# A change to a kernel

A Trainium2 kernel in raw Bass. Each change is traced through the code before it is run; then its result is given, and at the end why.

## The inputs

From the reference program:

~~~python
D_MODEL = 1024
BATCH = 1
SEQ = 512
DEPTH = 1
CHUNK = 64
QBLK = 128
MEM_LEN = 256
EPS = 1e-6
POOL_WIDTH = D_MODEL // 4
POOL_GROUPS = 4
POOL_GDIM = POOL_WIDTH // POOL_GROUPS
POOL_WINDOWS = (2, 4, 8, 16)
RWKV_WIDTH = D_MODEL // 4
RWKV_HEAD = 64
RWKV_HEADS = RWKV_WIDTH // RWKV_HEAD
D_DECAY_LORA = 64
D_AAA_LORA = 64
D_GATE_LORA = 128
RWKV_COLS = 3 * RWKV_WIDTH + D_DECAY_LORA + D_AAA_LORA + D_GATE_LORA
RWKV_SPLITS = tuple(int(i) for i in np.cumsum(
    [RWKV_WIDTH, RWKV_WIDTH, RWKV_WIDTH, D_DECAY_LORA, D_AAA_LORA]))
RWKV_GN_EPS = 64e-5
DIFF_WIDTH = D_MODEL // 2
DIFF_HEADS = 4
DIFF_VDIM = DIFF_WIDTH // DIFF_HEADS
DIFF_QK = DIFF_VDIM // 2
DIFF_COLS = 3 * DIFF_WIDTH
P_IN = POOL_WIDTH + RWKV_COLS + DIFF_COLS
XA_HEADS = 4
XA_HEAD = D_MODEL // XA_HEADS
D_FF = 2816
CONV_W = 3
F32 = jnp.float32
SGU_CHUNK = 128
SGU_GROUPS = 4
SGU_GROUP_DIM = 128
SGU_WIDTH = SGU_GROUPS * SGU_GROUP_DIM
N_HEADS = 8
HEAD_DIM = 64
IDX_HEADS = 8
IDX_DIM = 64
def setup_inputs(seed=0):
    out = dict(first_inputs(seed))
    for name, value in second_inputs(seed + 1).items():
        if name != "x":
            out[name + "_2"] = value
    for name, value in third_inputs(seed + 2).items():
        if name != "x":
            out[name + "_3"] = value
    return out
def setup_inputs(seed=0):
    import zlib
    import numpy as np
    out = dict(_drawn_inputs(seed))
    spreads = {}
    factors = {'xa_norm_g': 4.752, 'mem_norm_g': 3.297, 'xa_q_norm': 3.771, 'xa_k_norm': 4.059}
    for name, (base, spread) in spreads.items():
        noise = np.random.default_rng([zlib.crc32(name.encode()), seed]).standard_normal(out[name].shape)
        drawn = base * np.exp(spread * noise) if base else spread * noise
        out[name] = __import__('jax').numpy.asarray(drawn.astype(out[name].dtype))
    for name, factor in factors.items():
        out[name] = (out[name] * factor).astype(out[name].dtype)
    return out
~~~

## The kernel

This version passes the check below. Parts that the changes do not touch are left out, as marked.

~~~python
from contextlib import ExitStack, contextmanager
import math
import numpy as np
import concourse.bass as bass
from concourse import mybir
F32 = mybir.dt.float32
F32R = mybir.dt.float32r
ALU = mybir.AluOpType
ACT = mybir.ActivationFunctionType
AX = mybir.AxisListType.X
P = 128
D = 1024
KT = D // P
S = 512
# ... lines 15 to 20 left out
CH = 64
NCH = S // CH
HD = 64
# ... lines 24 to 56 left out
def shape_constants():
# ... lines 58 to 61 left out
    half = HD // 2
# ... lines 63 to 91 left out
    inv = np.float32(10000.0) ** (-np.arange(0, HD, 2, dtype=np.float32) / np.float32(HD))
# ... lines 93 to 102 left out
class Slabs:
# ... lines 104 to 124 left out
    def split_lo(self, eng, n):
        eng.wait_ge(self.hi_ready, n + 1)
        eng.tensor_tensor(self.lo[:, n % PARTS, :], self.ring[:, n % SLOTS, :], self.hi[:, n % PARTS, :].bitcast(F32),
                                     ALU.subtract).then_inc(self.lo_ready, 1)
    def hi_upto(self, act, n):
        while self.hi_next <= min(n, self.total - 1):
            self.split_hi(act, self.hi_next)
            self.hi_next += 1
# ... lines 133 to 136 left out
        at = slice(j * D // of, (j + 1) * D // of)
# ... lines 138 to 144 left out
        at = slice(j * D // of, (j + 1) * D // of)
# ... lines 146 to 170 left out
    def __init__(self, K, ctx, steps, rows, shape, norm=None, parts=ROW_PARTS, at=None, split=0, late=None):
        self.parts, self.split, self.late = parts, split, late
        self.norm, self.tiles = norm, shape[0] if len(shape) > 1 else 1
        self.nc, self.slabs, self.rows, self.steps, self.n0 = K.nc, K.slabs, rows, steps, K.slabs.n
# ... lines 175 to 235 left out
    nc.tensor.matmul(to, lhsT[0], rhs[0], start=start, stop=False)
    nc.tensor.matmul(to, lhsT[0], rhs[1], start=False, stop=False)
    return nc.tensor.matmul(to, lhsT[1], rhs[0], start=False, stop=stop)
def exact_hi(nc, to, lhsT, rhs, start):
    nc.tensor.matmul(to, lhsT[0], rhs[0], start=start, stop=False)
    nc.tensor.matmul(to, lhsT[1], rhs[0], start=False, stop=False)
def warm(K, bank, count, cols=512):
    for _ in range(count):
# ... lines 244 to 246 left out
        self.eng, self.sem, self.n = eng, sem, 0
# ... lines 248 to 254 left out
        self.ps = ctx.enter_context(nc.psum_tensor("ps", [P, 8, 512], F32))
        self.slabs = Slabs(nc, ctx, stream, total)
# ... lines 257 to 269 left out
    def sem(self, name):
        self.count += 1
        self.in_use.append(self.nc.alloc_semaphore(name=f"{name}_{self.count}"))
        return self.in_use[-1]
# ... lines 274 to 290 left out
    def buf(self, ctx, name, shape, dtype=F32):
        self.count += 1
        return ctx.enter_context(self.nc.sbuf_tensor(f"{name}_{self.count}", shape, dtype))
# ... lines 294 to 314 left out
    arrived, set_up = K.sem("inputs_arrived"), K.sem("eps_set")
# ... lines 316 to 337 left out
    def __init__(self, K, ctx, src, dst, gain, cols, arrived=None):
        self.arrived = arrived
        self.K, self.src, self.dst, self.gain, (self.lo, self.hi) = K, src, dst, gain, cols
# ... lines 341 to 347 left out
        self.lots = [(P, 0, full)] + ([(self.n % P, full, full + 1)] if self.n % P else [])
    def scalar(self, act):
        K, nc = self.K, self.K.nc
# ... lines 351 to 358 left out
        K, nc = self.K, self.K.nc
# ... lines 360 to 369 left out
        K, nc = self.K, self.K.nc
# ... lines 371 to 386 left out
def norm_stage(K, src, dst, gain, cols, transfers=None):
# ... lines 388 to 405 left out
def residual_norm(K, ctx, gain, cols, arrived=None):
    return Norm(K, ctx, lambda k: K.h[:, k, :], lambda k: K.xn[:, k, :], gain, cols, arrived)
class Group:
    def __init__(self, feed, banks, first, steps, filled, filled_before=0, joint=False):
        self.feed, self.banks, self.first, self.steps, self.filled, self.joint = feed, banks, first, steps, filled, joint
        self.before = filled_before
# ... lines 412 to 453 left out
        to, lhsT, rhs = K.ps[:, b, 0:cols], cut(feed.slab(i), b * P, (b + 1) * P), feed.acts(i)
# ... lines 455 to 460 left out
class Rows:
    def __init__(self, K, ctx, gain, n, scale=None, known=False, arrived=None, src=None, like=None, apart=False, at=OPERAND_AT):
        self.K, self.n, self.arrived, self.bias = K, n, arrived, K.eps_col
        self.src = src or (lambda k: K.h[:, k, 0:n])
# ... lines 465 to 469 left out
        self.apart = apart
# ... lines 471 to 474 left out
        self.lots = [(P, 0, full)] + ([(n % P, full, full + 1)] if n % P else [])
# ... lines 476 to 481 left out
        K = self.K
        self.gain, self.split, self.known, self.before = gain, split, known, None
# ... lines 484 to 487 left out
        self.split, self.before = True, before
# ... lines 489 to 498 left out
    def split_lo(self, dve, k):
        dve.wait_ge(self.hi_ready, k + 1)
        self.K.nc.vector.scalar_tensor_tensor(out=self.lo[:, k], in0=self.shaped(self.src(k)), scalar=self.K.vec(self.gain, k),
                                              in1=self.hi[:, k].bitcast(F32), op0=ALU.mult, op1=ALU.subtract).then_inc(self.lo_ready, 1)
# ... lines 503 to 514 left out
        K = self.K
# ... lines 516 to 520 left out
        K = self.K
# ... lines 522 to 529 left out
        K = self.K
# ... lines 531 to 536 left out
        K = self.K
# ... lines 538 to 540 left out
class CarriedRows(Rows):
# ... lines 542 to 551 left out
    def split_lo(self, dve, k):
        dve.wait_ge(self.hi_ready, k + 1)
        self.K.nc.vector.scalar_tensor_tensor(out=self.lo[:, k, META:T3], in0=self.h[:, k, 0:S], scalar=self.gains.both[:, k:k + 1],
                                              in1=self.hi[:, k, META:T3].bitcast(F32), op0=ALU.mult, op1=ALU.subtract).then_inc(self.lo_ready, 1)
# ... lines 556 to 581 left out
        self.K, self.ins, self.meta = K, ins, K.xn[:, :, 0:META]
# ... lines 583 to 586 left out
        K, nc = self.K, self.K.nc
        last = K.vec_all("norm_f_g_2")
# ... lines 589 to 597 left out
        self.K, self.h, self.to, self.rows, self.factor = K, K.h, K.xn, rows, factor
# ... lines 599 to 648 left out
    def __init__(self, K, rows, name, tiles, banks, behind=0, early=False, first=0):
        self.K, self.nc, self.slabs, self.rows, self.tiles, self.count = K, K.nc, K.slabs, rows, tiles, tiles + behind
# ... lines 651 to 671 left out
        rows, at, part = self.rows, self.tile(i), self.slabs.parts(self.n0 + i)
# ... lines 673 to 684 left out
        rows, at, part = self.rows, self.tile(i), self.slabs.parts(self.n0 + i)
# ... lines 686 to 691 left out
    def product(self, pe, i, at=None, beside=None):
# ... lines 693 to 701 left out
        slabs, rows, n = self.slabs, self.rows, self.n0 + i
        at = self.tile(i) if at is None else at
# ... lines 704 to 727 left out
    def token_major(self, pe, i, j, banks, filled, beside=None):
        n, last = self.n0 + i, KT // 2 - 1
# ... lines 730 to 742 left out
        rows, slabs = self.rows, self.slabs
# ... lines 744 to 764 left out
        rows, slabs = self.rows, self.slabs
# ... lines 766 to 785 left out
    def __init__(self, K, ctx, name, rows, ups, downs, parts=None):
# ... lines 787 to 790 left out
        self.hid_hi_ready, self.hid_lo_ready, self.filled = (K.sem(f"{name}_{x}") for x in ("hid_hi_ready", "hid_lo_ready", "filled"))
# ... lines 792 to 799 left out
        slabs, rows, nc = self.slabs, self.rows, self.nc
# ... lines 801 to 876 left out
        self.K, self.then = K, then
        self.filled, self.added = K.sem("out_filled"), K.sem("h_added")
# ... lines 879 to 905 left out
        K, feed, then = self.K, self.feed, self.then
# ... lines 907 to 917 left out
        self.K, self.minus_lambda, self.ins = K, minus_lambda, ins
# ... lines 919 to 921 left out
        self.prod = K.buf(ctx, "lambda_products", [P, HD])
        self.arrived, self.summed, self.exped = (K.sem(n) for n in ("lambda_arrived", "lambda_summed", "lambda_exped"))
# ... lines 924 to 941 left out
        self.K, self.u, self.y, self.ins, self.w = K, pool_u, y, ins, w
# ... lines 943 to 946 left out
        self.arrived, self.chain = K.sem("pool_arrived"), K.sem("pool_chain")
    def start_product(self):
        self.filled = self.K.sem("pool_filled")
# ... lines 950 to 973 left out
        K = self.K
# ... lines 975 to 977 left out
        K = self.K
# ... lines 979 to 982 left out
def front_1_stage(K, y, pool_u, z, V, diff_qk, diff_v, dist, minus_lambda, pooled, ins):
    nc = K.nc
    POOL, QK, DV, TILES = 8, 10, 18, 22
    TANH, KK, RK, NORM = 5, 8, 12, 13
# ... lines 987 to 991 left out
    zm = z[:, :, 1:1 + S]
# ... lines 993 to 997 left out
    with ExitStack() as local:
# ... lines 999 to 1013 left out
        with K.stage() as block:
# ... lines 1015 to 1130 left out
            def _(dve):
# ... lines 1132 to 1140 left out
                for i in range(TILES):
# ... lines 1142 to 1186 left out
                    if i == KK + 5:
                        dve.wait_ge(decays, 2)
                        dve.wait_ge(b_ready, 1)
                        nc.vector.scalar_tensor_tensor(out=a_t[:], in0=kk[:], scalar=-1.0, in1=p_before, op0=ALU.mult, op1=ALU.mult)
                        nc.vector.tensor_copy(p_end[:], p_now[:].rearrange("p t (c i) -> p t c i", i=CH)[:, :, :, CH - 1]).then_inc(weighed, 1)
                        lam.vector(dve, link)
            @block.gpsimd
            def _(pool):
# ... lines 1195 to 1204 left out
                nc.gpsimd.tensor_tensor(b_t[:], kk[:], iclr[:], ALU.mult).then_inc(b_ready, 1)
# ... lines 1206 to 1208 left out
                pool.wait_ge(b_ready, 1)
                nc.gpsimd.tensor_tensor(b_t[:], b_t[:], p_inv, ALU.mult).then_inc(k_ready, 1)
                pool.wait_ge(weighed, 1)
# ... lines 1212 to 1228 left out
def token_tiles_stage(K, jobs, rows, tiles):
    nc = K.nc
    ready, drained = K.sem("turned"), K.sem("turned_out")
    lots = [(src, place, t, min(4, tiles - t)) for src, place in jobs for t in range(0, tiles, 4)]
# ... lines 1233 to 1248 left out
BASE, SQUARE = 16, 32
class LowerBlocks:
    def __init__(self, K, groups, sets, lower, inverse, part, wide, sides, amat, invT, unit):
        self.K, self.nc, self.groups, self.sets = K, K.nc, groups, sets
        self.lower, self.inverse, self.part, self.wide, self.sides = lower, inverse, part, wide, sides
        self.amat, self.invT, self.unit = amat, invT, unit
        self.per = SQUARE // 2
    def windows(self, flat, g, n):
        at = flat[g * SQUARE:(g + 1) * SQUARE, n * self.per * self.unit + g * SQUARE:]
# ... lines 1258 to 1260 left out
    def side(self, e, rows):
        return self.sides[0:rows, e:e + 1]
    def take(self, link):
        nc, rows = self.nc, self.groups * SQUARE
        for n in range(self.sets):
            for g in range(self.groups):
                last = nc.vector.transpose(self.turned(g, n), self.windows(self.amat, g, n))
                if (n, g) != (self.sets - 1, self.groups - 1):
                    last.then_inc(link.sem, 1)
                    link.n += 1
        link(last)
        link(nc.vector.tensor_scalar(self.lower, self.wide[:, :, :, BASE:SQUARE], self.side(1, rows), None, ALU.mult))
        link(nc.vector.scalar_tensor_tensor(out=self.lower, in0=self.wide[:, :, :, 0:BASE], scalar=self.side(0, rows), in1=self.lower, op0=ALU.mult, op1=ALU.add))
# ... lines 1274 to 1283 left out
    def place(self, link, placed):
        nc, rows = self.nc, self.groups * SQUARE
        for e in range(2):
            link(nc.vector.tensor_scalar(self.wide[:, :, :, e * BASE:(e + 1) * BASE], self.inverse.rearrange("p n s r -> p n r s"), self.side(e, rows), None, ALU.mult))
        for n in range(self.sets):
            for g in range(self.groups):
                last = nc.vector.transpose(self.windows(self.invT, g, n), self.turned(g, n))
            last.then_inc(placed, 1)
# ... lines 1292 to 1296 left out
def rwkv_chunk_stage(K, V, tok, out, state, mem_rows, ins):
    nc = K.nc
    (_, a_t, b_t, k_t, r_t, _, _) = V
    (a_tok, v_tok) = tok
    (x1, x2, rbk) = out
    rb, rk = rbk[0:CH], rbk[CH:P]
    PAIRS, LOTS = 2, 4
    with ExitStack() as local:
        masks_in = K.buf(local, "rwkv_masks", [P, 3 * CH + 2])
        spare = K.xn[:].rearrange("p k t -> p (k t)")
        amat, a_blocks = (spare[:, n * PAIRS * NCH * P:(n + 1) * PAIRS * NCH * P].rearrange("p (q c i) -> p q c i", q=PAIRS, c=NCH) for n in range(2))
        invT, b_blocks = (K.buf(local, n, [P, PAIRS, NCH, P]) for n in ("rwkv_invT", "rwkv_b_blocks"))
        r_blocks = K.at("rwkv_r_blocks", [P, PAIRS, NCH, P], mem_rows.lo_at)
        lower, inverse, part, wide = (K.buf(local, f"rwkv_lower_{n}", [P, 1, *shape]) for n, shape in (
# ... lines 1311 to 1327 stand in the diff
            return K.ps[:, 4 * q + b, :].rearrange("p (c i) -> p c i", i=CH)
        def pair(q, b):
            return K.ps[0:CH, 4 * q + b:4 * q + b + 2, :].rearrange("p b (c i) -> p (b c) i", i=P)
        def blocks(t, q, o):
            return t[half[o], q, :, half[o]]
        def vectors(t, q, o):
            return t[half[o], q, :].rearrange("p (c i) -> p c i", i=CH)
        def of(t, lot, rows=slice(0, P)):
            n = NCH // 2
            return t[rows, lot // 2, lot % 2 * n:(lot % 2 + 1) * n]
        def z_bank(lot, rows=P):
            return K.ps[0:rows, 4 * (lot // 2) + lot % 2, 0:NCH // 2 * CH].rearrange("p (c i) -> p c i", i=CH)
        def t_bank(lot, rows=P, width=P):
            return K.ps[0:rows, 4 * (lot // 2) + 2 + lot % 2, 0:NCH // 2 * width].rearrange("p (c i) -> p c i", i=width)
        def upper(x):
            return x.rearrange("p (g e i) -> p g e i", e=2, i=BASE)[:, :, 1, :]
        def head_bank(q, b):
            return K.ps[0:SQUARE, 4 * q + b, 0:NCH * SQUARE].rearrange("p (c i) -> p c i", i=SQUARE)
        def head_part(t, q, o):
            return t[0:SQUARE, q, :, o * SQUARE:(o + 1) * SQUARE]
        with K.stage() as block:
            @block.sync
            def _(sp):
                sp.dma_start(masks_in[:], ins["c_levels_r"]).then_inc(arrived, 16)
                for q in range(PAIRS):
                    sp.wait_ge(filled[q], RB + 1)
                mem_rows.load(sp, ins)
            @block.gpsimd
            def _(pool):
                nc.gpsimd.memset(b_blocks[:, 1], 0.0).then_inc(b_zeroed, 1)
                nc.gpsimd.memset(a_blocks, 0.0).then_inc(zeroed, 1)
                nc.gpsimd.memset(r_blocks[:], 0.0).then_inc(zeroed, 1)
                base.clear(nc.gpsimd, unit_set)
                pool.wait_ge(unit_set, 1)
                base.unit_diagonal(nc.gpsimd, unit_set)
                nc.gpsimd.memset(invT[:], 0.0).then_inc(zeroed, 1)
                pool.wait_ge(zeroed, 3)
                pool.wait_ge(arrived, 16)
                for q in range(PAIRS):
                    pool.wait_ge(raw_out[q], 2)
                    for o in range(2):
                        nc.gpsimd.tensor_tensor(akT[:, q, o], akT[:, q, o], mask(1, half[1]), ALU.mult).then_inc(ak_masked, 1)
                pool.wait_ge(placed, 1)
                for q in range(PAIRS):
                    pool.wait_ge(raw_out[q], 6)
                    for o in range(2):
                        nc.gpsimd.tensor_tensor(rk[:, 2 * q + o], rk[:, 2 * q + o], mask(2, half[1]), ALU.mult).then_inc(rb_masked, 1)
                pool.wait_ge(ak_masked, 2 * PAIRS)
                pool.wait_ge(rb_masked, 2 * PAIRS)
# ... lines 1377 to 1382 left out
            def _(pe):
                def products(q, b, tokens, heads):
                    for c in range(NCH):
                        last = nc.tensor.matmul(pair(q, b)[:, c, :], tokens[:, q, c * CH:(c + 1) * CH], heads[:, q, c, :], start=True, stop=True)
                    last.then_inc(filled[q], 1)
                warm(K, 0, 4)
                for q in range(PAIRS):
                    pe.wait_ge(b_ready, 2 * (q + 1))
                    products(q, 0, a_t, b_blocks)
                for q in range(PAIRS):
                    pe.wait_ge(a_ready, 2 * (q + 1))
                    products(q, 2, k_t, a_blocks)
                for q in range(PAIRS):
                    pe.wait_ge(r_ready, 2 * (q + 1))
                    pe.wait_ge(drained[q], 2)
                    products(q, 0, b_t, r_blocks)
                for q in range(PAIRS):
                    pe.wait_ge(raw_out[q], 2)
                    products(q, 2, k_t, r_blocks)
# ... lines 1402 to 1416 stand in the diff
                    for c in range(NCH // 2):
                        last = nc.tensor.transpose(t_bank(lot)[:, c, :], of(invT, lot)[:, c, :], K.ident)
                    last.then_inc(turned[lot], 1)
                for lot in range(LOTS):
                    pe.wait_ge(z_out[lot], 1)
                    pe.wait_ge(inv_out[lot], 1)
                    for c in range(NCH // 2):
                        last = nc.tensor.matmul(z_bank(lot)[:, c, :], of(inv, lot)[:, c, :], of(prod, lot)[:, c, :], start=True, stop=True)
                    last.then_inc(d_filled[lot], 1)
                for q in range(PAIRS):
                    for lot in (2 * q, 2 * q + 1):
                        pe.wait_ge(d_added[lot], P // SQUARE)
                    for c in range(NCH):
                        for o in range(2):
                            at = o * CH
                            last = nc.tensor.matmul(head_bank(q, o)[:, c, :], amat[half[o], q, c, at:at + SQUARE], invT[half[o], q, c, at + SQUARE:at + CH], start=True, stop=True)
                            if c == NCH - 1:
                                last.then_inc(zh_filled, 1)
                    for c in range(NCH):
                        for o in range(2):
                            rows = slice(o * CH, o * CH + SQUARE)
                            last = nc.tensor.transpose(head_bank(q, 2 + o)[:, c, :], invT[rows, q, c, rows], K.ident[rows, rows])
                            if c == NCH - 1:
                                last.then_inc(turned_h, 1)
                for h in range(2 * PAIRS):
                    q, o = divmod(h, 2)
                    pe.wait_ge(zh_out, h + 1)
                    pe.wait_ge(invh_out, h + 1)
# ... lines 1445 to 1458 stand in the diff
                link = Chain(dve, chain)
                nc.vector.memset(b_blocks[:, 0], 0.0).then_inc(b_zeroed, 1)
                nc.vector.memset(amat, 0.0).then_inc(a_zeroed, 1)
                dve.wait_ge(a_zeroed, 1)
                dve.wait_ge(arrived, 16)
                for q in range(PAIRS):
                    dve.wait_ge(filled[q], AMAT + 1)
                    for o in range(2):
                        nc.vector.tensor_tensor(blocks(amat, q, o), pair(q, 0)[:, :, half[o]], mask(0), ALU.mult).then_inc(drained[q], 1)
                for q in range(PAIRS):
                    dve.wait_ge(drained[q], 2)
                base.take(link)
                dve.wait_ge(unit_set, 2)
# ... lines 1472 to 1477 stand in the diff
                    for g in range(P // SQUARE):
                        rows = slice(g * SQUARE, g * SQUARE + BASE)
                        at = of(invT, lot, rows)[:, :, g * SQUARE + BASE:(g + 1) * SQUARE]
                        nc.vector.tensor_tensor(at, z_bank(lot)[rows, :, g * BASE:(g + 1) * BASE], at, ALU.add).then_inc(d_added[lot], 1)
# ... lines 1482 to 1492 stand in the diff
                    act.wait_ge(zero, count)
                    for q in range(PAIRS):
                        for o in range(2):
                            nc.scalar.activation(blocks(to, q, o), vectors(src, q, o), ACT.Copy).then_inc(ready, 1)
                def copy(n, b, to):
                    for q in range(PAIRS):
                        act.wait_ge(filled[q], n + 1)
                        for o in range(2):
                            nc.scalar.activation(to(q, o), pair(q, b)[:, :, half[o]], ACT.Copy).then_inc(raw_out[q], 1)
                place(b_blocks, b_t, b_ready, b_zeroed, 2)
                place(a_blocks, a_t, a_ready, zeroed, 1)
                copy(AK, 2, lambda q, o: akT[:, q, o])
# ... lines 1505 to 1513 stand in the diff
                    act.wait_ge(z_filled[lot], 1)
                    nc.scalar.activation(of(prod, lot), z_bank(lot), ACT.Copy).then_inc(z_out[lot], 1)
                    act.wait_ge(turned[lot], 1)
                    nc.scalar.activation(of(inv, lot), t_bank(lot), ACT.Copy).then_inc(inv_out[lot], 1)
                for h in range(2 * PAIRS):
                    q, o = divmod(h, 2)
                    act.wait_ge(zh_filled, h + 1)
# ... lines 1521 to 1539 stand in the diff
        at, words = K.next_at(), KT * MEM
        self.hi_at = at + (OPERAND_AT - at) % BOUNDARY
        self.lo_at = self.hi_at + 4 * words
        self.hi, self.lo = (laid(x, [KT, MEM], MEM) for x in K.spaces(ctx, "mem_normed", OPERAND_AT, words))
        self.squares, self.total, self.scale = squares, spare[:, 0:MEM], spare[:, MEM:2 * MEM]
        self.rstd = K.buf(ctx, "mem_rstd", [P, 2])
        self.tiles, self.lots = [(0, P), (P, MEM)], [(P, 0, 2)]
        self.arrived = [a for a in (K.sem("mem_arrived_first"), K.sem("mem_arrived_rest")) for _ in range(KT // 2)]
# ... lines 1548 to 1566 left out
class Memory:
# ... lines 1568 to 1575 left out
    def bank(self, j):
        return 7 - j % 2
    def product(self, pe, j):
# ... lines 1579 to 1588 left out
        else:
            half, step = divmod(j - KT, 4)
            if step == 0:
                pe.wait_ge(self.v_out if half else self.k_out, 2 if half else KT)
# ... lines 1593 to 1600 left out
    def take_key(self, dve, j):
# ... lines 1602 to 1605 left out
        K.nc.vector.tensor_tensor(self.k[:, j, :], K.ps[:, self.bank(j), 0:MEM], self.rows.scale, ALU.mult).then_inc(self.k_out, 1)
    def take_values(self, act, half):
        K = self.K
        for t in range(2):
            if t:
                act.wait_ge(K.slabs.used, self.n0 + KT + 4 * half + 4)
            else:
                act.wait_ge(self.half_filled, half + 1)
            K.nc.scalar.activation(self.v[:, t, half * 512:(half + 1) * 512], K.ps[:, 6 + t, :], ACT.Copy, scale=self.rows.rstd[:, t:t + 1]).then_inc(self.v_out, 1)
class RecurrentNorm:
# ... lines 1616 to 1619 left out
    def begin(self):
        self.mean_filled, self.centred, self.var_filled, self.rooted, self.inverted, self.chain, self.even_done, self.odd_done = (self.K.sem(f"rwkv_{n}") for n in (
            "mean_filled", "centred", "var_filled", "rooted", "inverted", "norm_chain", "even_done", "odd_done"))
    def bank(self, t):
        return self.K.ps[:, 6 + t, :]
    def means(self, pe):
        for t in range(2):
            self.K.nc.tensor.matmul(self.bank(t), self.K.blk, self.yraw[:, t, :], start=True, stop=True).then_inc(self.mean_filled, 1)
    def variances(self, pe):
        for t in range(2):
            pe.wait_ge(self.centred, t + 1)
            self.K.nc.tensor.matmul(self.bank(t), self.K.blk, self.var[:, t, :], start=True, stop=True).then_inc(self.var_filled, 1)
    def free(self, pe):
        pe.wait_ge(self.rooted, 2)
    def roots(self, act):
        for t in range(2):
            act.wait_ge(self.var_filled, t + 1)
            self.K.nc.scalar.activation(self.var[:, t, :], self.bank(t), ACT.Sqrt, bias=self.K.gn_eps_col, scale=1.0 / HD).then_inc(self.rooted, 1)
# ... lines 1638 to 1665 left out
class RecurrentOut:
# ... lines 1667 to 1675 left out
    def tensor(self, pe):
# ... lines 1677 to 1696 left out
        for b in range(KT):
            for j in range(KT - 2, KT):
# ... lines 1699 to 1701 left out
                elif j == KT - 1:
                    mm.then_inc(group.filled, 1)
# ... lines 1704 to 1723 left out
def rwkv_scan_stage(K, V, tok, mats, y, state, memory, norm):
# ... lines 1725 to 1728 left out
    PAIRS = 2
    with ExitStack() as local:
# ... lines 1731 to 1733 left out
        u_filled, u_ready, s_filled, s_ready, y_filled, y_out, chain = (K.sem(n) for n in (
            "u_filled", "u_ready", "s_filled", "s_ready", "y_filled", "y_out", "scan_chain"))
        gain_chain = K.sem("rwkv_gain_chain")
        half = [slice(o * HD, (o + 1) * HD) for o in range(2)]
# ... lines 1738 to 1740 left out
        with K.stage() as block:
# ... lines 1742 to 1786 left out
            def _(dve):
                link = Chain(dve, chain)
                for c in range(NCH):
                    dve.wait_ge(u_filled, c + 1)
                    grid = K.ps[0:CH, c % 2, 0:4 * HD].rearrange("p (h i) -> p h i", i=HD)
                    nc.vector.tensor_tensor(uv_tok[0:CH, c, :].rearrange("p (h i) -> p h i", i=HD), grid, x2[:, :, c, :], ALU.add).then_inc(u_ready, 1)
# ... lines 1793 to 1802 left out
                    for q in range(PAIRS):
                        for o in range(2):
                            nc.vector.scalar_tensor_tensor(out=state[half[o], (c + 1) % 2, q, half[o]], in0=pairs(P, 2 + c % 2, P)[half[o], q, half[o]],
                                                           scalar=p_end[half[o], q, c:c + 1], in1=kept[half[o], q, :], op0=ALU.mult, op1=ALU.add).then_inc(s_ready, 1)
# ... lines 1807 to 1817 left out
def head_norm_stage(K, groups, beside, jobs, tile_rows, tile_count):
# ... lines 1819 to 1829 left out
    with ExitStack() as local:
# ... lines 1831 to 1833 left out
        squared, squared_too, summed, rooted, inverted, widened, spread, applied = (K.sem(n) for n in (
            "head_squared", "head_squared_too", "head_summed", "head_rooted", "head_inverted", "head_widened", "head_spread", "head_applied"))
        wide_before = [sum(len(shares(m)) for m in range(n) if groups[m][1] == 2) for n in range(G + 1)]
        sources = [src for g in groups for src, _, _ in g[0]]
        def sums_at(n, rows, a, b):
            return K.ps[0:rows, n % 2, a:b]
# ... lines 1840 to 1846 stand in the diff
            each = 2
            return range(AHEAD + each * n, len(lots) if n == G + 1 else min(len(lots), AHEAD + each * (n + 1)))
# ... lines 1849 to 1869 stand in the diff
                        last = nc.tensor.transpose(lot_bank(n)[:, i * P:(i + 1) * P], src[:, (t0 + i) * tile_rows:(t0 + i + 1) * tile_rows], K.ident)
                    last.then_inc(turned, 1)
                def sums(n):
                    tiles, heads, _, _ = groups[n]
                    if (firsts[n + 1] + 1) // 2:
                        pe.wait_ge(squared, (firsts[n + 1] + 1) // 2)
# ... lines 1876 to 1966 left out
def attention_stage(K, units, rows, scores, value, place, bias=None, diagonal=None, parts=1, ramp=False, minus_lambda=None, width=HD, value_rows=None, first=None, late=None, woven=None, paired=False, depth=2):
# ... lines 1968 to 1976 left out
    EXP, NORM, TURN, TURN_OUT, VALUE, OUT = 1, 2, 3, 4, 5, 6
    KEEP = TURN - EXP + 2
# ... lines 1979 to 1982 left out
    with ExitStack() as local:
# ... lines 1984 to 1989 left out
        padded, spread, scored, maxed, exped, inverted, p_ready, turned, pT_out, o_filled, o_out, chain = (K.sem(n) for n in (
            "att_padded", "factors_spread", "scored", "maxed", "exped", "inverted", "p_ready", "p_turned", "pT_out", "o_filled", "o_out", "att_chain"))
        def bank(u, part, n):
            lo = (u % 2) * 1024 + part * 512
            return flat[0:rows, lo:lo + n]
# ... lines 1995 to 2001 left out
        with K.stage() as block:
# ... lines 2003 to 2107 left out
            def _(act):
# ... lines 2109 to 2126 left out
                def out_pair(u):
                    m = u // 2
                    if u % 2:
                        act.wait_ge(o_filled, m + 1)
                        nc.scalar.activation(place(units[u], 0), K.ps[0:P, 6 + m % 2, 0:rows], ACT.Copy).then_inc(o_out, 1)
# ... lines 2132 to 2147 left out
            def _(pool):
# ... lines 2149 to 2152 left out
                for u in range(U):
# ... lines 2154 to 2156 left out
                    inv = stat[0:rows, u % KEEP, 0, 3:4]
                    if parts == 1:
                        nc.gpsimd.tensor_scalar(pp[:, 0, 0:keys], pp[:, 0, 0:keys], inv, None, ALU.mult).then_inc(p_ready, 1)
                    else:
                        nc.gpsimd.tensor_scalar(factors[0:rows, u % KEEP, :], K.ident[0:rows, 0:rows], inv, None, ALU.mult).then_inc(spread, 1)
def mixer_1(K, y, ins):
    nc = K.nc
    with ExitStack() as mix:
        z = K.buf(mix, "rwkv_z", [P, 8, 1 + S])
        with ExitStack() as rec:
            V = [K.buf(rec, n, [P, 2, S]) for n in ("rwkv_gate", "rwkv_a", "rwkv_b", "rwkv_k", "rwkv_r", "rwkv_bonus")]
            V.append(K.buf(rec, "rwkv_p_ends", [P, 2, NCH]))
            pool_w = K.buf(rec, "pool_w", [P, 2, P])
            zm = z[:, :, 1:1 + S]
            with ExitStack() as early:
# ... lines 2172 to 2177 left out
                front_1_stage(K, y, pool_u, z, V, diff_qk, diff_v, dist, minus_lambda, pooled, ins)
                with ExitStack() as att:
# ... lines 2180 to 2183 left out
                            link(nc.vector.tensor_scalar(biases[:, h, :], dist[:], -float(2.0 ** (-8.0 * (h + 1) / 4)), None, ALU.mult))
                    def scores(unit, part, lo, hi, to):
                        h, i, _ = unit
                        rows = slice(part * HD, (part + 1) * HD)
                        return nc.tensor.matmul(to, diff_qk[rows, h, i * P:(i + 1) * P], diff_qk[rows, 4 + h, lo:hi], start=True, stop=True)
                    attention_stage(K, units, P, scores, lambda h, t, d: diff_v[:, t, h * P:(h + 1) * P],
# ... lines 2190 to 2199 stand in the diff
            x1 = spare[:, 0:2 * S].rearrange("p (q c i) -> p q c i", q=2, c=NCH)
            x2 = spare[0:CH, 2 * S:6 * S].rearrange("p (h c i) -> p h c i", h=4, c=NCH)
            rbk = K.buf(rec, "rbkT", [P, 4, NCH, CH])
            flat = K.xn[:].rearrange("p k t -> p (k t)")
            xa_k = flat[:, 0:KT * MEM].rearrange("p (k t) -> p k t", k=KT)
            xa_v = flat[:, KT * MEM:2 * KT * MEM].rearrange("p (t f) -> p t f", t=2)
            def mem(k, count=None):
                quarter = V[1 + k // 4][:].rearrange("p t (h i) -> p (t h) i", i=MEM)
                return quarter[:, k % 4:k % 4 + count, :] if count else quarter[:, k % 4, :]
            state = K.buf(rec, "rwkv_state", [P, 2, 2, P])
            rows = MemoryRows(K, rec, mem, xa_k, spare[:, 6 * S:6 * S + 2 * MEM])
            rwkv_chunk_stage(K, V, (a_tok, uv_tok[CH:P]), (x1, x2, rbk), state, rows, ins)
            rows.renew(split=True)
            norm = RecurrentNorm(K, y)
            rwkv_scan_stage(K, V, (bk_tok, uv_tok), (x1, x2, rbk), y, state, Memory(K, rows, xa_k, xa_v), norm)
# ... lines 2215 to 2238 left out
def cross_front_stage(K, rows, q, k, y, root, norm):
# ... lines 2240 to 2244 left out
    place = {lane: n for n, lane in enumerate(line)}
# ... lines 2246 to 2352 left out
def conv_ffn_1(K, rows, y, then):
    nc = K.nc
    with ExitStack() as local:
# ... lines 2356 to 2362 left out
        conv, gelu, chain, multiplied = (K.sem(n) for n in ("conv_done", "gelu_done", "conv_chain", "ffn_multiplied"))
# ... lines 2364 to 2476 left out
def front_2_stage(K, sgu, rows, u, vg, q, v, k, k_odd, qi, ki, stacked, wi, scores, spare, ins):
    nc = K.nc
    IDX, QI, VG, KK, QQ, UU, VV, SLABS = 0, 1, 5, 9, 13, 17, 21, 25
# ... lines 2480 to 2492 left out
    place = {lane: n for n, lane in enumerate(line)}
    table, part, relu = spare[:, 0:2, :], spare[:, 2:4, :], spare[:, 4:6, :]
    wide_w = spare[:, 6, :]
    with ExitStack() as local:
# ... lines 2497 to 2503 left out
        def bank(j):
            return j % 6
# ... lines 2506 to 2526 left out
        with K.stage() as block:
            @block.sync
            def _(sp):
# ... lines 2530 to 2533 left out
                half = HD // 2
# ... lines 2535 to 2588 left out
            def _(act):
                def take(to, j, filled, first, func):
                    if j < first + 3:
                        act.wait_ge(filled, j - first + 1)
                    else:
                        cols.done(act, j)
                    nc.scalar.activation(to[:, j - first, :], K.ps[:, bank(j), :], func, scale=rows.rstd[:, j - first:j - first + 1]).then_inc(taken, 1)
# ... lines 2596 to 2732 left out
def gates_select_stage(K, rows, gate, scores, mask, spare, ins):
# ... lines 2734 to 2736 left out
    with ExitStack() as local:
# ... lines 2738 to 2743 left out
        arrived, chain = K.sem("causal_arrived"), K.sem("select_chain")
# ... lines 2745 to 2858 left out
def merge_stage(K, yb, gate, merged):
    nc = K.nc
    filled, gated, late = K.sem("merge_filled"), K.sem("merge_gated"), K.sem("merge_late_gates")
# ... lines 2862 to 3045 left out
def mix_in_3_stage(K, network, fq, fk, fv, gin, wide_heads, causal, scale, factor, ins):
    nc = K.nc
    TILES, GDN, FV, FQ, FK = 25, 1, 13, 17, 21
    NORM, TURN, SUMS = 16, FV + 2, 6
# ... lines 3050 to 3359 left out
def gdn_rates_stage(K, wide_heads, q, q0, tok, last_decay, k_wide, zeroed, keys, values, rooms, ins):
# ... lines 3361 to 3363 left out
    lots = [(src[:, t, :], to[:, c:c + n, t * P:(t + 1) * P], c, n, to is k_tok)
            for src, to in ((values[0], values[1]), (keys, k_tok)) for t in range(4) for c, n in ((0, 4), (4, NC3 - 4))]
    SPREADS, FIRST = 2 * QUAD, 4
    with ExitStack() as local:
        turned, turned_out, spread, chain, q_filled, q_out, last_in, picked, cleared, tiles_turned, tiles_out = (K.sem(n) for n in (
# ... lines 3369 to 3376 left out
        with K.stage() as block:
# ... lines 3378 to 3426 left out
            def _(act):
                heads_of = pair[:].rearrange("p i (o x) -> p (i o) x", x=HD)
                nc.scalar.activation(heads_of, K.ident[:, 0:8].unsqueeze(2).to_broadcast((P, 8, HD)), ACT.Copy).then_inc(picked, 1)
                def take(n):
                    _, to, _, count, key = lots[n]
                    act.wait_ge(tiles_turned, n + 1)
                    if key:
                        act.wait_ge(cleared, 1)
                    nc.scalar.activation(to, tile(n)[:, 0:count * P].rearrange("p (i c) -> p i c", c=P), ACT.Copy).then_inc(tiles_out, 1)
# ... lines 3436 to 3456 left out
class GateRows:
# ... lines 3458 to 3469 left out
    def split_lo(self, k):
        return self.K.nc.vector.scalar_tensor_tensor(out=self.lo[k], in0=self.src(k), scalar=self.K.vec(self.gain, k),
                                                     in1=self.hi[k].bitcast(F32), op0=ALU.mult, op1=ALU.subtract)
LOTS = 2 * NC3
UNITS, GROUPS, SPREAD = QUAD * LOTS, 3, 3
# ... lines 3475 to 3490 left out
def gdn_chunk_stage(K, gin, wide_heads, tok, k_tok, v_tok, out, rooms, state):
    nc = K.nc
    (kcdT, value, attnT) = out
    masks, amat, invT, inverse, lower, part, turning = rooms.masks, rooms.amat, rooms.invT, rooms.inverse, rooms.lower, rooms.part, rooms.turning
# ... lines 3495 to 3499 left out
    with ExitStack() as local:
        chain = K.sem("gdn_chain")
# ... lines 3502 to 3505 left out
        masked, turned, inv_out, z_filled, z_out, d_filled, d_added, x_filled, x_out = ([K.sem(f"gdn_{n}_{r}") for r in range(SPREAD)] for n in (
# ... lines 3507 to 3516 left out
        def bank(b, rows=C3, width=C3):
            return K.ps[0:rows, b, 0:QUAD * C3].rearrange("p (i j) -> p i j", j=C3)[:, :, 0:width]
# ... lines 3519 to 3550 left out
        with K.stage() as block:
            @block.tensor
            def _(pe):
# ... lines 3554 to 3577 left out
                def step(n, l, second):
# ... lines 3579 to 3587 left out
                    if l == TOP:
                        whole = r == SPREAD - 1 or n >= LOTS // 2
# ... lines 3590 to 3604 left out
                def result(n):
# ... lines 3606 to 3608 left out
                    whole = units(invT, n, slice(0, P))
# ... lines 3610 to 3760 left out
def gdn_scan_stage(K, mats, k_tail, q0, last_decay, y, gate_rows, state, rooms):
# ... lines 3762 to 3764 left out
    with ExitStack() as local:
# ... lines 3766 to 3769 left out
        v_filled, v_ready, s_filled, s_ready, y_filled, y_out, chain = (K.sem(n) for n in (
            "gdn_v_filled", "gdn_v_ready", "gdn_s_filled", "gdn_s_ready", "gdn_y_filled", "gdn_y_out", "gdn_scan_chain"))
        hi_ready = K.sem("gate_rows_hi_ready")
        half = [slice(o * HD, (o + 1) * HD) for o in range(2)]
# ... lines 3774 to 3831 left out
def merge_3_stage(K, yf, yg, gates, merge_rows, merged):
    nc = K.nc
    filled, drained, gated = K.sem("merge3_filled"), K.sem("merge3_drained"), K.sem("merge3_gated")
# ... lines 3835 to 3994 left out
def conv_ffn_3(K, rows, out):
    nc = K.nc
    with ExitStack() as local:
# ... lines 3998 to 4004 left out
        conv, silu, chain, multiplied = (K.sem(n) for n in ("conv3_done", "silu_done", "conv3_chain", "ffn3_multiplied"))
# ... lines 4006 to 4061 left out
def block_3(K, ins, out):
    with ExitStack() as mix:
# ... lines 4064 to 4090 left out
        with ExitStack() as gdn:
            q0 = K.buf(gdn, "gdn_q0", [P, 4, T3])
            tok = K.buf(gdn, "gdn_tok_rates", [C3, 4, NC3, 8])
            last_decay = K.buf(gdn, "gdn_last_decay", [P, QUAD, NC3])
            wide_k = K.buf(gdn, "gdn_k_tok", [P, NC3, 512])
            k_tok, v_tok = wide_k[0:C3], K.buf(gdn, "gdn_v_tok", [C3, NC3, 512])
# ... lines 4097 to 4209 left out
~~~

## The check

Each version is built for the chip and then run in the instruction-level simulator with its race detector on. The run must end, and the outputs must be finite and agree with the reference within bounds. A version can fail by a data race, a semaphore race, a deadlock, NaN or inf, wrong values, a read of memory that it has not written, or a refusal by the build. The simulator fills memory that was never written with NaN and refuses most reads of bytes that still belong to an earlier tile. The race detector takes semaphore waits and drains, with what follows from them, as order. Queue order serves between TensorE's matmuls and transposes, except in the row-tile case below; on another engine it does not order a compute instruction's write after an earlier compute instruction's read, whatever the distance. It also counts as data races, when nothing orders them, two engines on one PSUM bank and 32-partition quadrant, reads included; two matmuls from different row tiles of one tiling mode into one bank and quadrant; and two Pool instructions in which different Q7 cores both read or both write the same 16 partitions, the cores being counted from each operand's start partition. A wait on an engine's compute instruction covers its earlier compute instructions. Most reads of SBUF or PSUM bytes last written under another tensor's name are refused, padding included.

## Change 1, to the kernel above

~~~diff
--- before.py
+++ after.py
@@ -1311,17 +1311,18 @@
             ("blocks", (BASE, BASE)), ("inverses", (BASE, BASE)), ("part", (BASE * BASE // 4,)), ("turned", (BASE, SQUARE))))
         base = LowerBlocks(K, P // SQUARE, 1, lower[:], inverse[:], part[:], wide[:], masks_in[:, 3 * CH:],
                            amat.rearrange("p q c i -> p (q c i)"), invT[:].rearrange("p q c i -> p (q c i)"), P)
-        inv, prod = r_blocks, a_blocks[:, :, :, 0:CH]
+        inv, prod = b_blocks, a_blocks[:, :, :, 0:CH]
         akT = K.at("rwkv_akT", [P, PAIRS, 2, NCH, CH], mem_rows.hi_at)[CH:P]
-        low = b_blocks[0:CH].rearrange("p q c i -> p q (c i)").rearrange("p q (o c i) -> p q o c i", o=2, c=NCH)
-        arrived, zeroed, b_zeroed, a_zeroed, unit_set, chain, a_ready, b_ready, r_ready, placed, ak_masked, rb_masked, w_filled, w_out, zh_filled, turned_h, zh_out, invh_out, dh_filled, low_out, low_ready, x_filled = (K.sem(f"rwkv_{n}") for n in (
+        weighed = a_blocks[:, :, :, CH:P]
+        arrived, zeroed, b_zeroed, a_zeroed, unit_set, chain, a_ready, b_ready, r_ready, placed, ak_masked, rb_masked, w_filled, w_out, zh_filled, turned_h, zh_out, invh_out, dh_filled, whole, x_filled = (K.sem(f"rwkv_{n}") for n in (
             "masks_arrived", "blocks_zeroed", "b_zeroed", "A_zeroed", "unit_set", "chunk_chain", "a_blocks_ready", "b_blocks_ready", "r_blocks_ready",
-            "inverses_placed", "ak_masked", "rb_masked", "w_filled", "w_out", "zh_filled", "turned_h", "zh_out", "invh_out", "dh_filled", "low_out", "low_ready", "x_filled"))
+            "inverses_placed", "ak_masked", "rb_masked", "w_filled", "w_out", "zh_filled", "turned_h", "zh_out", "invh_out", "dh_filled", "inverses_whole", "x_filled"))
         filled, drained, raw_out = ([K.sem(f"rwkv_{n}_{q}") for q in range(PAIRS)] for n in ("pairs_filled", "A_drained", "raw_out"))
         z_filled, z_out, turned, inv_out, d_filled, d_added = ([K.sem(f"rwkv_{n}_{lot}") for lot in range(LOTS)] for n in (
             "z_filled", "z_out", "turned", "inv_out", "d_filled", "d_added"))
         half = [slice(o * CH, (o + 1) * CH) for o in range(2)]
         AMAT, AK, RB, RK = range(4)
+        EARLY = 6
         def mask(n, rows=slice(0, CH)):
             return masks_in[rows, n * CH:(n + 1) * CH].unsqueeze(1).to_broadcast((CH, NCH, CH))
         def bank(q, b):
@@ -1402,15 +1403,15 @@
                 for q in range(PAIRS):
                     pe.wait_ge(raw_out[q], 6)
                     pe.wait_ge(ak_masked, 2 * (q + 1))
-                    for o in range(2):
-                        h = 2 * q + o
-                        for c in range(NCH):
-                            last = nc.tensor.matmul(bank(q, 2 + o)[0:CH, c, :], akT[:, q, o, c, :], v_tok[:, c, h * HD:(h + 1) * HD], start=True, stop=True)
-                        last.then_inc(w_filled, 1)
+                    for c in range(NCH):
+                        for o in range(2):
+                            h = 2 * q + o
+                            last = nc.tensor.matmul(bank(q, 2)[half[o], c, :], akT[:, q, o, c, :], v_tok[:, c, h * HD:(h + 1) * HD], start=True, stop=True)
+                    last.then_inc(w_filled, 1)
                 warm(K, 0, 5)
                 pe.wait_ge(placed, 1)
                 for lot in range(LOTS):
-                    pe.wait_ge(w_out, 2 * (lot // 2 + 1))
+                    pe.wait_ge(w_out, lot // 2 + 1)
                     for c in range(NCH // 2):
                         last = nc.tensor.matmul(z_bank(lot)[:, c, :], of(amat, lot)[:, c, :], upper(of(invT, lot)[:, c, :]), start=True, stop=True)
                     last.then_inc(z_filled[lot], 1)
@@ -1445,14 +1446,14 @@
                     for c in range(NCH):
                         last = nc.tensor.matmul(head_bank(q, o)[:, c, :], head_part(inv, q, o)[:, c, :], head_part(prod, q, o)[:, c, :], start=True, stop=True)
                     last.then_inc(dh_filled, 1)
-                for h in range(2 * PAIRS):
-                    q, o = divmod(h, 2)
-                    pe.wait_ge(low_ready, h + 1)
+                for q in range(PAIRS):
+                    pe.wait_ge(whole, 2 * (q + 1))
                     for c in range(NCH):
-                        last = nc.tensor.matmul(bank(q, o)[0:CH, c, :], a_tok[:, c, h * HD:(h + 1) * HD], low[:, q, o, c, :], start=True, stop=True)
+                        last = nc.tensor.matmul(bank(q, 2)[:, c, :], invT[:, q, c, :], weighed[:, q, c, :], start=True, stop=True)
                     last.then_inc(x_filled, 1)
                     for c in range(NCH):
-                        last = nc.tensor.matmul(bank(q, 2 + o)[0:CH, c, :], low[:, q, o, c, :], x2[:, h, c, :], start=True, stop=True)
+                        for o in range(2):
+                            last = nc.tensor.matmul(bank(q, 0)[half[o], c, :], a_tok[half[o], c, q * HD:(q + 1) * HD], blocks(invT, q, o)[:, c, :], start=True, stop=True)
                     last.then_inc(x_filled, 1)
             @block.vector
             def _(dve):
@@ -1472,6 +1473,10 @@
                 base.solve(link)
                 dve.wait_ge(zeroed, 3)
                 base.place(link, placed)
+                for q in range(PAIRS):
+                    dve.wait_ge(filled[q], RK + 1)
+                for k in range(EARLY):
+                    mem_rows.split_lo(dve, k)
                 dve.wait_ge(placed, 1)
                 for lot in range(LOTS):
                     dve.wait_ge(d_filled[lot], 1)
@@ -1482,11 +1487,14 @@
                 for h in range(2 * PAIRS):
                     q, o = divmod(h, 2)
                     dve.wait_ge(dh_filled, h + 1)
-                    dve.wait_ge(low_out, h + 1)
-                    nc.vector.tensor_copy(low[0:SQUARE, q, o, :, SQUARE:CH], head_bank(q, o)).then_inc(low_ready, 1)
-                for k in range(KT):
+                    at = invT[o * CH:o * CH + SQUARE, q, :, o * CH + SQUARE:(o + 1) * CH]
+                    nc.vector.tensor_copy(at, head_bank(q, o)).then_inc(whole, 1)
+                for k in range(EARLY, KT):
                     mem_rows.split_lo(dve, k)
                 K.slabs.lo_upto(dve, K.slabs.n + 2)
+                for q in range(PAIRS):
+                    dve.wait_ge(x_filled, 2 * q + 1)
+                    nc.vector.tensor_copy(x2[:, 2 * q + 1], bank(q, 2)[half[1]])
             @block.scalar
             def _(act):
                 def place(to, src, ready, zero, count):
@@ -1505,9 +1513,9 @@
                 place(r_blocks, r_t, r_ready, zeroed, 2)
                 copy(RB, 0, lambda q, o: rb[:, 2 * q + o])
                 copy(RK, 2, lambda q, o: rk[:, 2 * q + o])
-                for h in range(2 * PAIRS):
-                    act.wait_ge(w_filled, h + 1)
-                    nc.scalar.activation(x2[:, h], bank(h // 2, 2 + h % 2)[0:CH], ACT.Copy).then_inc(w_out, 1)
+                for q in range(PAIRS):
+                    act.wait_ge(w_filled, q + 1)
+                    nc.scalar.activation(weighed[:, q], bank(q, 2), ACT.Copy).then_inc(w_out, 1)
                 for k in range(KT):
                     mem_rows.split_hi(act, k)
                 for lot in range(LOTS):
@@ -1521,19 +1529,14 @@
                     nc.scalar.activation(head_part(prod, q, o), head_bank(q, o), ACT.Copy).then_inc(zh_out, 1)
                     act.wait_ge(turned_h, h + 1)
                     nc.scalar.activation(head_part(inv, q, o), head_bank(q, 2 + o), ACT.Copy).then_inc(invh_out, 1)
-                    if o:
-                        for side in range(2):
-                            nc.scalar.activation(low[:, q, side], blocks(invT, q, side), ACT.Copy).then_inc(low_out, 1)
+                K.slabs.hi_upto(act, K.slabs.n + 2)
                 for k in range(KT):
                     mem_rows.take_square(act, k)
-                for h in range(2 * PAIRS):
-                    q, o = divmod(h, 2)
-                    if h == 2:
-                        K.slabs.hi_upto(act, K.slabs.n + 2)
-                    act.wait_ge(x_filled, 2 * h + 1)
-                    nc.scalar.activation(x1[half[o], q], bank(q, o)[0:CH], ACT.Copy)
-                    act.wait_ge(x_filled, 2 * h + 2)
-                    nc.scalar.activation(x2[:, h], bank(q, 2 + o)[0:CH], ACT.Copy)
+                for q in range(PAIRS):
+                    act.wait_ge(x_filled, 2 * q + 1)
+                    nc.scalar.activation(x2[:, 2 * q], bank(q, 2)[half[0]], ACT.Copy)
+                    act.wait_ge(x_filled, 2 * q + 2)
+                    nc.scalar.activation(x1[:, q], bank(q, 0), ACT.Copy)
 class MemoryRows(Rows):
     def __init__(self, K, ctx, mem, squares, spare):
         self.K, self.n, self.mem, self.src, self.bias, self.apart = K, MEM, mem, mem, K.eps_col, False
@@ -1840,7 +1843,7 @@
         def spread_at(n, a, b):
             lo = (2 + 2 * (n % 3)) * 512
             return flat[:, lo + a:lo + b]
-        lots = [(src, place, t, min(4, tile_count - t)) for src, place in jobs for t in range(0, tile_count, 4)]
+        lots = [(src, place, t, min(4, tile_count - t), apart) for src, place, apart in jobs for t in range(0, tile_count, 4)]
         turned, even_out, odd_out = K.sem("tok_turned"), K.sem("tok_even_out"), K.sem("tok_odd_out")
         AHEAD = 3
         def lots_at(n):
@@ -1849,21 +1852,27 @@
         def lot_bank(n):
             return K.ps[0:tile_rows, 3 + 2 * (n % 3), :]
         def take(e, n):
-            src, place, t0, k = lots[n]
+            src, place, t0, k, apart = lots[n]
             e.wait_ge(turned, n + 1)
-            return place(t0, k), lot_bank(n)[:, 0:k * P].rearrange("p (i c) -> p i c", c=P)
+            from_ = lot_bank(n)[:, 0:k * P].rearrange("p (i c) -> p i c", c=P)
+            if apart:
+                to = place(t0, k)
+                return [(to[o * HD:(o + 1) * HD], from_[:, :, o * HD:(o + 1) * HD]) for o in range(2)]
+            return [(place(t0, k), from_)]
         def take_even(act, n):
-            to, src = take(act, n)
-            nc.scalar.activation(to, src, ACT.Copy).then_inc(even_out, 1)
+            for to, src in take(act, n):
+                last = nc.scalar.activation(to, src, ACT.Copy)
+            last.then_inc(even_out, 1)
         def take_odd(dve, n):
-            to, src = take(dve, n)
-            nc.vector.tensor_copy(to, src).then_inc(odd_out, 1)
+            for to, src in take(dve, n):
+                last = nc.vector.tensor_copy(to, src)
+            last.then_inc(odd_out, 1)
         beside.start_product()
         with K.stage() as block:
             @block.tensor
             def _(pe):
                 def turn(n):
-                    src, _, t0, k = lots[n]
+                    src, _, t0, k, _ = lots[n]
                     if n >= 3:
                         pe.wait_ge(odd_out if (n - 3) % 2 else even_out, (n - 3) // 2 + 1)
                     for i in range(k):
@@ -2190,10 +2199,11 @@
                                     lambda unit, d: y[:, 4 + unit[0], unit[1] * P:(unit[1] + 1) * P],
                                     bias=lambda unit: biases[:, unit[0], (3 - unit[1]) * P:4 * P],
                                     parts=2, minus_lambda=minus_lambda, width=P, first=slopes)
-            a_tok = K.buf(rec, "a_tok", [CH, NCH, 256])
+            a_tok = K.buf(rec, "a_tok", [P, NCH, 2 * HD])
             bk_tok, uv_tok = (K.buf(rec, n, [P, NCH, 256]) for n in ("bk_tok", "uv_tok"))
-            jobs = [(src[:, t, :], (lambda c, n, tok=tok, t=t: tok[:, c:c + n, t * P:(t + 1) * P]))
-                    for src, tok in zip((V[1], V[2], V[3], zm[:, 4:6, :]), (a_tok, bk_tok[0:CH], bk_tok[CH:P], uv_tok[CH:P])) for t in range(2)]
+            jobs = [(V[1][:, t, :], (lambda c, n, t=t: a_tok[:, c:c + n, t * HD:(t + 1) * HD]), True) for t in range(2)]
+            jobs += [(src[:, t, :], (lambda c, n, tok=tok, t=t: tok[:, c:c + n, t * P:(t + 1) * P]), False)
+                     for src, tok in zip((V[2], V[3], zm[:, 4:6, :]), (bk_tok[0:CH], bk_tok[CH:P], uv_tok[CH:P])) for t in range(2)]
             norms = [([(y[:, 4 + h, :], y[:, 4 + h, :], K.vec("diff_subln"))], 1, P, SUBLN) for h in range(4)]
             head_norm_stage(K, norms, pooled, jobs, CH, NCH)
             spare = z[:].rearrange("p k t -> p (k t)")
~~~

### Trace

1. The hunks, in order.
- H1: `inv` moves from `r_blocks` to `b_blocks`; `low` goes; `weighed = a_blocks[:, :, :, CH:P]`; `whole` replaces `low_out`, `low_ready`; `EARLY = 6`.
- H2: the W matmuls write `bank(q, 2)[half[o]]`; one `w_filled` per pair; the `w_out` wait becomes `lot // 2 + 1`.
- H3: the final matmuls read `invT`, `weighed`, `a_tok[half[o]]`; they write `bank(q, 2)`, then `bank(q, 0)[half[o]]`.
- H4: DVE runs `split_lo` 0..5 early, after `filled[q] >= RK + 1`.
- H5: DVE copies `head_bank(q, o)` into `invT` and `bank(q, 2)[half[1]]` into `x2[:, 2q+1]`.
- H6: ACT copies `bank(q, 2)` into `weighed`.
- H7: the `low` copies go; `hi_upto` moves earlier; ACT copies `bank(q, 2)[half[0]]` and `bank(q, 0)`.
- H8, H9: `apart` lots; H10: `a_tok` becomes [128, 8, 128].

2. Counts. `w_filled` and `w_out` each reach 2; the waits are 1, 1, 2, 2 for lots 0..3. `whole` reaches 4; waits 2 and 4. `x_filled` reaches 4: DVE waits 1, 3; ACT waits 1, 2, 3, 4. Each semaphore has one incrementing engine, so every value is met by one increment.

3. `inv` on `b_blocks`. Does the ACT write overtake a PE read? `products(q, 0, a_t, b_blocks)` increments `filled[q]` to 1; ACT has passed `act.wait_ge(filled[q], n + 1)` for RK, value 4, before `of(inv, lot)` is written. The zeroing memsets are covered by `b_zeroed` 2. The later `head_part(inv, ...)` write follows `turned_h`, a PE increment issued after the d matmuls that read `inv`. Closed by those waits.

4. `weighed`, columns 64..127 of `a_blocks`, beside `prod` in columns 0..63: disjoint. The PE reads of `a_blocks` end at `filled[q]` 2, and `act.wait_ge(w_filled, q + 1)` covers them. ACT's own earlier write `blocks(a_blocks, q, 1)` is behind `a_ready`, which PE waited on before `w_filled`. All 128 partitions of bank 2 (q=0) or 6 (q=1) are written, both halves, 8 chunks by 64 columns = 512. The final PE read is behind `w_out`.

5. Row tiles in H2. Both o take `akT` and `v_tok` from partitions 64..127: one row tile, two column tiles. Banks 2 and 6 were last read by `copy(RK, 2, ...)`, closed by `pe.wait_ge(raw_out[q], 6)`. Each matmul has `start=True, stop=True`, so nothing accumulates.

6. Early `split_lo`. `r_blocks` lies at `mem_rows.lo_at`; its last reader is now `products(q, 2, k_t, r_blocks)`, value 4 = `RK + 1`, which DVE waits on. `split_hi` on ACT overwrites `akT` only after `w_filled` 2. Is there a cycle? `hi_ready` needs `w_filled`, which needs `raw_out` 6 and `ak_masked`; `raw_out` 6 depends on `drained`, given by DVE earlier, `ak_masked` does not. `placed` is issued before the new waits. The body of `split_hi` for memory rows is left out. No cycle in the printed lines.

7. The DVE write into `invT` rows `o*64..o*64+32`, columns `o*64+32..o*64+64`. Shapes are [32, 8, 32] on both sides. PE read those elements in the zh matmul `invT[half[o], q, c, at + SQUARE:at + CH]`; `dh_filled` is a later PE increment and covers it. DVE's earlier writes there (`base.place`) are behind `dve.wait_ge(placed, 1)`. For h=1, q=0 DVE reads bank 1, quadrant 0; for h=0 it reads bank 0 while PE writes bank 1. The banks differ.

8. Final PE writes, q=0. `pe.wait_ge(whole, 2)`, then bank 2 on 128 partitions. Its last ACT read, `head_bank(0, 2)`, is behind `invh_out` 1, already waited. Then bank 0: last DVE read is h=0, covered by `whole` 2. o=0 uses rows 0..63 and writes partitions 0..63; o=1 uses rows 64..127 and writes 64..127. Different row tiles, but quadrants 0,1 against 2,3, so the rule on one bank and quadrant is not met. Earlier writes from another row tile into bank 0 are behind the dh chain of semaphores. For q=1 the banks are 6 and 4, with `whole` 4 and `invh_out` 4.

9. Two engines on bank 2. After `x_filled` 1, ACT reads partitions 0..63 and DVE reads 64..127, while PE writes bank 0. The Trainium skill, PSUM — Partial Sum Buffer, states that different quadrants of one bank run clean together. For q=1 the same holds in bank 6. ACT's read of bank 0 waits for 2.

10. The removed `low` copies. They carried `low_out`, waited on only by DVE to order two writes of `low`; `low` is gone. The removed `x2` staging leaves `x2` with one write per head: ACT 0, 2; DVE 1, 3. All four heads are written. These end without increments; ordering to the scan rests on `K.stage()`, whose lines are left out.

11. Values. Old x2[h] = low^T · W, with `low` the 64×64 block of `invT` plus the upper-right corner. New: the whole 128×128 `invT[:, q, c, :]` as lhsT, so the cross-head blocks must be zero. `memset(invT[:], 0.0)` zeroes all; `place` writes 32×32 diagonal windows, `d_added` writes inside them, step 7 writes inside a head's block. Off-diagonal blocks stay zero, giving head o on partitions `half[o]`. Old x1[half[o], q] = a_tok_h^T · low; the new matmul lands the same product on `half[o]`.

12. `a_tok`. Job t transposes `V[1][:, t, :]`; `from_` is [64 tokens, k, 128], columns being heads 2t and 2t+1. `to[o*64:(o+1)*64]` of `a_tok[:, c:c+k, t*64:(t+1)*64]` takes columns `o*64..`, which is head 2t+o. The matmul reads `a_tok[half[o], c, q*64:(q+1)*64]`, head 2q+o. Size per partition falls from 8 KiB to 4 KiB. The job order and count (8 jobs, 16 lots) are kept. The source starts at partition 0 and the output at 64, each with 64 partitions; `bk_tok[CH:P]` already takes that form on both engines, and the reverse shift in H5 has a single PSUM input and an fp32 SBUF output. Only the last copy increments; a wait on it covers the first, and the two copies write disjoint partitions. The size shift moves `mem_rows.hi_at`, which is realigned by `% BOUNDARY`.

13. `hi_upto` earlier on ACT. Its waits are in `split_hi`, left out. It stays after every ACT increment that PE needs for dh, and before the `x_filled` waits; PE needs nothing from ACT after `invh_out`. DVE's `lo_upto` needs `hi_ready`, now not behind `x_filled`. Whether `jobs` has another caller of `head_norm_stage` is left out.

14. Weighing. No printed line gives a race, a cycle or a wrong index. The riskiest new access is the pair of reads of `bank(q, 2)` by ACT and DVE, closed by `half[0]` against `half[1]`, and next the early `split_lo` over `r_blocks`, closed by `dve.wait_ge(filled[q], RK + 1)`. The version is expected to pass.

Verdict before the run: it passes the check (chance of passing: 77 in 100).

### Result

The version passed the check. It also gave the right result on a Trainium2 chip.

## Why change 1 passed

A near version failed with a data race:

~~~text
RaceCondition: Single-core race (core 0)
WRITE(rwkv_r_blocks_2305) without proper synchronization with prior op WRITE(mem_normed_115) which is DVE instruction #335, but this WRITE is only synchronized with DVE instructions through #334.
[cut]
~~~

From that version to this one:

~~~diff
--- before.py
+++ after.py
@@ -1312,7 +1312,7 @@
         base = LowerBlocks(K, P // SQUARE, 1, lower[:], inverse[:], part[:], wide[:], masks_in[:, 3 * CH:],
                            amat.rearrange("p q c i -> p (q c i)"), invT[:].rearrange("p q c i -> p (q c i)"), P)
-        inv, prod = r_blocks, a_blocks[:, :, :, 0:CH]
+        inv, prod = b_blocks, a_blocks[:, :, :, 0:CH]
         akT = K.at("rwkv_akT", [P, PAIRS, 2, NCH, CH], mem_rows.hi_at)[CH:P]
-        weighed = b_blocks[:].rearrange("p q c i -> p q (c i)")[:, :, 0:NCH * HD]
+        weighed = a_blocks[:, :, :, CH:P]
         arrived, zeroed, b_zeroed, a_zeroed, unit_set, chain, a_ready, b_ready, r_ready, placed, ak_masked, rb_masked, w_filled, w_out, zh_filled, turned_h, zh_out, invh_out, dh_filled, whole, x_filled = (K.sem(f"rwkv_{n}") for n in (
             "masks_arrived", "blocks_zeroed", "b_zeroed", "A_zeroed", "unit_set", "chunk_chain", "a_blocks_ready", "b_blocks_ready", "r_blocks_ready",
@@ -1450,5 +1450,5 @@
                     pe.wait_ge(whole, 2 * (q + 1))
                     for c in range(NCH):
-                        last = nc.tensor.matmul(bank(q, 2)[:, c, :], invT[:, q, c, :], weighed[:, q, c * HD:(c + 1) * HD], start=True, stop=True)
+                        last = nc.tensor.matmul(bank(q, 2)[:, c, :], invT[:, q, c, :], weighed[:, q, c, :], start=True, stop=True)
                     last.then_inc(x_filled, 1)
                     for c in range(NCH):
@@ -1474,4 +1474,6 @@
                 dve.wait_ge(zeroed, 3)
                 base.place(link, placed)
+                for q in range(PAIRS):
+                    dve.wait_ge(filled[q], RK + 1)
                 for k in range(EARLY):
                     mem_rows.split_lo(dve, k)
@@ -1514,5 +1516,5 @@
                 for q in range(PAIRS):
                     act.wait_ge(w_filled, q + 1)
-                    nc.scalar.activation(weighed[:, q], K.ps[:, 4 * q + 2, :], ACT.Copy).then_inc(w_out, 1)
+                    nc.scalar.activation(weighed[:, q], bank(q, 2), ACT.Copy).then_inc(w_out, 1)
                 for k in range(KT):
                     mem_rows.split_hi(act, k)
~~~

The riskiest place is the early `mem_rows.split_lo(dve, k)` for k = 0..5. It writes `mem_rows.lo`, and `r_blocks` is laid on the same bytes: `K.at("rwkv_r_blocks", [P, PAIRS, NCH, P], mem_rows.lo_at)`. The rule, from the code and the check's statement: bytes shared under two names need every use of either name ordered against the writes under the other, and none of those writes may fall on data still to be read.

One line removes the reported fault, and a second states the order of the last read. `inv, prod = b_blocks, ...` ends the use of `r_blocks` at `products(q, 2, k_t, r_blocks)`, the fourth increment of `filled[q]`. `dve.wait_ge(filled[q], RK + 1)`, value 4, puts the early splits after that read.

The near version kept `inv` on `r_blocks`. Its message names a write to `rwkv_r_blocks` unordered with an earlier DVE write to `mem_normed`, instruction #335, while ordered only through #334. The printed lines leave one such write, ACT's copy into `of(inv, lot)`: it follows DVE only through `placed`, by way of `pe.wait_ge(placed, 1)` and `turned[lot]`, and `placed` is the last DVE increment issued before the first early `split_lo`, which fits #334 and #335. The later `head_part(inv, ...)` write is behind `d_added`, which DVE gives after the early splits. On a chip the two writes would corrupt one another's data (not run). In the kernel before the change all `split_lo` calls followed `dh_filled` 4, after the last use of `inv`. No run isolates the added `filled` wait; the message shows only the write pair. The wait may be redundant: the printed `Rows.split_lo` waits on `hi_ready`, and ACT runs `split_hi` only after its own wait for `filled[q]` 4, but the body of `split_hi` is left out.

The trace in hindsight. The forecast was right. Steps 3 and 6 decided it: `inv` leaves `r_blocks`, and the wait for `filled[q]` 4 precedes the early splits. The trace treated the move of `inv` as a risk to `b_blocks`, not as the line that frees `mem_rows.lo`. Step 7's "DVE's earlier writes there (`base.place`)" is false, since `place` writes diagonal 32×32 windows; rows `o*64..+32`, columns `o*64+32..+64` hold only the Pool memset, covered by `dve.wait_ge(zeroed, 3)`. Steps 6, 10 and 13 rested on left-out lines (`split_hi`, `K.stage()`, other callers); the pass settles them.

To carry over. When a write is moved earlier into bytes that a `K.at` tensor shares, list every alias of that tensor, later reuse such as `inv` included, and check that each last read and write is ordered before the moved write.
